# A change to a kernel

A Trainium2 kernel in raw Bass. Each change is traced through the code before it is run; then its result is given, and at the end why.

## The inputs

From the reference program:

~~~python
D_MODEL = 1024
BATCH = 1
SEQ = 512
DEPTH = 1
HEAD_DIM = 128
HEADS_PER_GROUP = 4
DILATION_GROUPS = ((128, 1), (512, 4), (2048, 16))
N_GROUPS = 3
ATT_WIDTH = HEADS_PER_GROUP * HEAD_DIM
QKV_WIDTH = N_GROUPS * ATT_WIDTH
BAND_BLOCK = 128
LRU_WIDTH = D_MODEL
LRU_BLOCKS = 16
LRU_BLOCK_DIM = LRU_WIDTH // LRU_BLOCKS
CONV_WIDTH = 4
LRU_C = 8.0
N_BRANCHES = 2
NORM_EPS = 1e-6
NEG_INF = -1e30
SPLIT_SIZES = (QKV_WIDTH, QKV_WIDTH, QKV_WIDTH, ATT_WIDTH, LRU_WIDTH, LRU_WIDTH, N_BRANCHES * D_MODEL)
IN_WIDTH = 3 * QKV_WIDTH + ATT_WIDTH + 2 * LRU_WIDTH + N_BRANCHES * D_MODEL
DEPTH_2 = 2
GRID_W = 64
CTX_LEN = 256
D_MIX = D_MODEL
N_MIXERS = 4
GROUP_W = D_MIX // N_MIXERS
N_PARTS = 10
D_IN = N_PARTS * GROUP_W
CONV_A_K = 31
DIFF_HEADS = 4
DIFF_DQK = GROUP_W // (2 * DIFF_HEADS)
DIFF_DV = 2 * DIFF_DQK
ROPE_HALF = DIFF_DQK // 2
ROPE_BASE = 10000.0
Q_BLOCK = 128
CHUNK = 128
SG_GROUPS = 4
SG_DIM = GROUP_W // SG_GROUPS
CONV_D_K = 3
D_FF = 4 * D_MODEL
def setup_inputs(seed=0):
    out = dict(first_inputs(seed))
    for name, value in second_inputs(seed + 1).items():
        if name != "x":
            out[name + "_2"] = value
    return out
def setup_inputs(seed=0):
    import zlib
    import numpy as np
    out = dict(_drawn_inputs(seed))
    spreads = {}
    factors = {'b_mod': 3.873,
     'g_pre': 3.011,
     'conv_b': 6.335,
     'b_rg': 60.387,
     'b_ig': 48.782,
     'g_post': 3.747,
     'conv_a_b_2': 8.0,
     'ln_a_g_2': 7.551,
     'ln_a_b_2': 64.0,
     'lam_q1_2': 4.619,
     'lam_k1_2': 6.512,
     'lam_q2_2': 8.0,
     'lam_k2_2': 8.0,
     'subln_g_2': 7.421,
     'sg_ln_g_2': 8.0,
     'sg_ln_b_2': 64.0,
     'sg_b_2': 7.877,
     'norm2_g_2': 4.059}
    for name, (base, spread) in spreads.items():
        noise = np.random.default_rng([zlib.crc32(name.encode()), seed]).standard_normal(out[name].shape)
        drawn = base * np.exp(spread * noise) if base else spread * noise
        out[name] = __import__('jax').numpy.asarray(drawn.astype(out[name].dtype))
    for name, factor in factors.items():
        out[name] = (out[name] * factor).astype(out[name].dtype)
    return out
~~~

## The kernel

This version passes the check below. Parts that the changes do not touch are left out, as marked.

~~~python
import math
from contextlib import ExitStack
import numpy as np
import concourse.bass as bass
from concourse import mybir
F32 = mybir.dt.float32
F32R = mybir.dt.float32r
ACT = mybir.ActivationFunctionType
ALU = mybir.AluOpType
AX_X = mybir.AxisListType.X
P = 128
D = 1024
KT = D // P
T = 512
# ... lines 15 to 19 left out
CW = 256
WF = KT * CW
L2 = 2
GW = 256
TAPS_A = 31
FF = 4096
NFB = FF // D
XPA = TX + 60
XPD = TX + 4
CONV_STEPS = 2 * TAPS_A
# ... lines 30 to 36 stand in the diff
C_MRG = C_GL + N_GL
C_PB = C_MRG + N_MRG
C_ATT = C_PB + N_PB
C_PA = C_ATT + 2 * N_ATT
C_WO = C_PA + N_PA
C_L = C_WO + N_WO
N_WIN, N_WOUT, N_FF = 10, 4, 8 * NFB
HANDED = (C_GL + 1, C_MRG + N_MRG + 1, C_ATT + 1)
N_L = N_WIN + N_WOUT + N_FF
N_CHUNKS = C_L + L2 * N_L
M1, M2 = 3 * KT, 6 * KT
# ... lines 48 to 67 stand in the diff
            take(C_L + N_WIN + N_WOUT + 8 * b + m_, 2 if m_ < 4 else 1)
    assert t == N_MV
    return slots
MV_SLOTS = mv_slots()
# ... lines 72 to 77 left out
VOFF, NV = {}, 0
for _n, _k in VECS:
    VOFF[_n] = (NV, _k)
    NV += _k
class Plan:
    def __init__(self, l):
        self.per = 5 if l == 0 else 4
        self.units = 4 * self.per
        self.cut = 3 * self.per
        self.u0 = 20 * l
        self.a, self.b = (6, 68) if l == 0 else (6, 65)
        self.v_t = 1
        self.mean, self.sums, self.spread, self.turn, self.mix = (53, 56, 57, 60, 62) if l == 0 else (44, 49, 52, 56, 59)
# ... lines 91 to 101 left out
class Map:
    def __init__(self, nc, base):
        self.nc, self.base = nc, ceil32(base)
    def at(self, name, shape, kb, dt=F32):
        n = 4
        for s in shape[1:]:
            n *= s
        assert self.base + int(kb * 1024) + n <= self.nc.sbuf_usable_end, name
        return self.nc.alloc_sbuf_tensor_at(name, list(shape), dt, offset=self.base + int(kb * 1024))
class Chain:
    def __init__(self, eng, sem):
        self.eng, self.sem, self.n = eng, sem, 0
    def link(self, ins):
        ins.then_inc(self.sem, 1)
# ... lines 116 to 130 stand in the diff
            sem(f"{name}_{x}") for x in ("scaled", "high", "shifted", "low"))
def tile(ap, i):
    return ap[:, bass.ds(i, 1), :].rearrange("p o t -> p (o t)")
def build(nc, wst, mst, cbt, vec, xin, cin, gst, cst, msk, rop, row, sgw, sgb, out):
    with ExitStack() as ctx:
# ... lines 136 to 147 stand in the diff
        mvc = m.at("mvc", [P, 2 * M2], 86.0625)
        consts = m.at("consts", [P, 4 * P], 86.5)
        ident, ones, perm = consts[:, 0:P], consts[:, P:2 * P], consts[:, 2 * P:3 * P]
        avg = consts[:, 3 * P:4 * P]
        small = m.at("small", [P, 512], 88.5)
        mask = m.at("mask", [P, 772], 90.5)
        hxh = m.at("hxh", [P, KT, T], 96, F32R)
        hxl = m.at("hxl", [P, KT, T], 112, F32R)
        def vcol(name, j=0, n=None):
            o, k = VOFF[name]
            return vecs[:, o + j:o + (k if n is None else j + n)]
        cols = [0]
        def scol(n):
# ... lines 161 to 168 stand in the diff
        sdx, rsx, sdq, rsq, epsc = scol(4), scol(4), scol(2), scol(2), scol(1)
        nmx, lsum, rsum = scol(2), scol(2), scol(2)
        mod2_0 = cols[0]
# ... lines 172 to 178 left out
        banks = ctx.enter_context(nc.psum_tensor("banks", [P, 8, 512], F32))
        acc = banks[:, 0:4, :].rearrange("p (c b) t -> p c (b t)", c=2)
        aux = banks[:, 4:8, :]
# ... lines 182 to 185 left out
        score = flat[:, 2560:4096]
        y_att = [flat[:, 2048 + 1024 * c:2048 + 1024 * c + TX] for c in range(2)]
# ... lines 188 to 193 stand in the diff
        gates = m.at("gates", [P, 2 * KT, T], 128)
        gate_a = gates[:, 0:KT, :]
        mv_sb = m.at("mv_sb", [P, D], 156)
        mix = gates[:, KT:2 * KT, :]
        uc = m.at("uc", [P, KT, T], 160)
# ... lines 199 to 202 left out
        r_, i_, tau, a_, z_, x_ = (lr[:, k, :] for k in range(6))
        wgate = m.at("wgate", [P, 2, 2 * P], 76)
# ... lines 205 to 212 stand in the diff
        nsq = m.at("nsq", [P, KT, T], 160)
        nt_ = m.at("nt_", [P, 2, T], 192)
# ... lines 215 to 250 left out
        fxl = m.at("fxl", [P, KT, T], 160, F32R)
        fch = m.at("fch", [P, KT, TC], 176, F32R)
# ... lines 253 to 259 stand in the diff
        mv_loaded = [sem(f"mv_loaded{s}") for s in range(MV_RING)]
        mv_used, mv_half = sem("mv_used"), sem("mv_half")
        ld_c1, ld_c2 = sem("ld_c1"), sem("ld_c2")
        acc_ready = [sem(f"acc_ready{c}") for c in range(2)]
        acc_free = [sem(f"acc_free{c}") for c in range(2)]
        silu_c = sem("silu_c")
        mod_cols = sem("mod_cols")
        dve_step = sem("dve_step")
# ... lines 268 to 274 stand in the diff
        SC = Side(sem, "c_norm", TC, aux[:, 0, 0:2], aux[:, 2, 0:TC], sdq, rsq, ntc)
        eps_set, coefs = sem("eps_set"), sem("coefs")
        ctx_part, x_part, ctx_free, x_free = (sem(x) for x in ("ctx_part", "x_part", "ctx_free", "x_free"))
        u_tap0 = sem("u_tap0")
        g_loaded = [sem(f"g_loaded{s}") for s in range(2)]
# ... lines 280 to 282 left out
        at_vt, at_vn, at_s, at_m, at_nm, at_e, at_p, at_t, at_pt, at_o, at_out = (
            sem(f"at_{x}") for x in ("vt", "vn", "s", "m", "nm", "e", "p", "t", "pt", "o", "out"))
# ... lines 285 to 288 left out
        ld_ctx, ld_vec = sem("ld_ctx"), sem("ld_vec")
# ... lines 290 to 295 left out
        m_mean, m_cen, m_sq, m_st, m_sd, m_rs, m_bc, m_t, m_fin, gelus = (
            sem(f"ln_{x}") for x in ("mean", "cen", "sq", "st", "sd", "rs", "bc", "t", "fin", "gelu"))
# ... lines 298 to 300 left out
        q_s, q_m, q_e, q_w, q_t, q_pt, q_o, q_on = (
            sem(f"diff_{x}") for x in ("s", "m", "e", "w", "t", "pt", "o", "on"))
        o_sq, o_var, o_sd, o_n, o_t = (sem(f"sub_{x}") for x in ("sq", "var", "sd", "n", "t"))
        sg_added = sem("sg_added")
# ... lines 305 to 311 stand in the diff
            n_ff.append(Norm(SX, True))
            c_mix.append(Norm(SC, True))
# ... lines 314 to 317 left out
        def attend(pe, hp):
            base = 8 * hp
            for c in range(2):
                pe.wait_ge(acc_free[c], C_ATT + (hp + 1) * N_ATT)
# ... lines 322 to 369 left out
        def attend_act(act, hp):
            base = 8 * hp
            def exps(u):
                act.wait_ge(at_nm, u + 1)
                act.activation(s_sb[:, u % 2, :], s_sb[:, u % 2, :], ACT.Exp, bias=nmx[:, u % 2:u % 2 + 1],
                               accum_out=lsum[:, u % 2:u % 2 + 1]).then_inc(at_e, 1)
# ... lines 376 to 422 left out
        def layer(pe, l, gemm, norm_sums, norm_spread, wait_low, weights, step):
# ... lines 424 to 426 left out
            nj = 6 if l == 0 else 4
# ... lines 428 to 444 left out
            def scores(v):
                h, j = v // p.per, v % p.per
                st = stack[h % 2]
# ... lines 448 to 671 left out
        def layer_act(act, l, split, norm_square, norm_root, norm_high, mod_shift):
# ... lines 673 to 760 left out
            def scaled(v):
# ... lines 762 to 764 left out
                for e in range(1 if j < 4 else 2):
                    ins = act.activation(onat[:, j + e, 64 * h:64 * h + 64], vals[:, 64 * e:64 * e + 64], ACT.Identity,
                                         scale=drs[:, z + 2 * e:z + 2 * e + 1])
# ... lines 768 to 923 left out
            if l == 0:
# ... lines 925 to 931 stand in the diff
                for k in range(KT):
                    norm_high(SX, n_mix[1], hxh, k, mod_shift(0, k, 0))
# ... lines 934 to 939 left out
        def layer_dve(dve, link, l, split, norm_inverse, norm_scale, modulate, modulation, coefficients):
# ... lines 941 to 943 left out
            nj = wx // P
# ... lines 945 to 958 left out
            def rotate(b):
                src, scale = qk[b], (QSCALE, 1.0)[b]
# ... lines 961 to 975 left out
            def conv(count):
                for _ in range(min(count, CONV_STEPS - taps[0])):
                    tap, c = taps[0] // 2, taps[0] % 2
# ... lines 979 to 982 left out
                    else:
                        dve.wait_ge(conv_step, CONV_STEPS * l + taps[0] - 1)
                        ins = dve.scalar_tensor_tensor(aconv[:, c, 0:wc], gpad[:, c, tap:tap + wc], w,
# ... lines 986 to 988 left out
            for j in range(5):
                n = base + j
                if j == 1:
                    dve.wait_ge(pads, l + 1)
                    for c in range(2):
                        dve.wait_ge(acc_free[c], n + 1)
                        for o, d, w in ((0, 15, T), (T, T + 45, TC))[:2 if two else 1]:
                            ins = dve.tensor_tensor(gpad[:, c, d:d + w], av[:, c, o:o + w], sigt[:, c, o:o + w], ALU.mult)
# ... lines 997 to 1160 left out
            def residual(t, c, part, segs, done):
                for z in segs:
# ... lines 1163 to 1165 left out
                    ins = dve.scalar_tensor_tensor(x_, acc[:, c, o:o + w], small[:, bass.ds(2 * t + g0, 1)], x_,
# ... lines 1167 to 1199 left out
            def ff(b, end=False):
                for i in range(2):
                    for s in range(2):
                        n = 8 * b + (base + 2 * i + s)
                        for c in range(2):
# ... lines 1205 to 1211 left out
                            ins = dve.tensor_tensor(fxl[:, t, :], fsq[:, c, 0:T], fxh[:, t, :].bitcast(F32), ALU.subtract)
                            if two:
                                ins = dve.tensor_tensor(fcl[:, t, :], fsq[:, c, T:TX], fch[:, t, :].bitcast(F32),
# ... lines 1215 to 1218 left out
                for i in range(4):
# ... lines 1220 to 1240 left out
                    if end and two and i == 2:
                        ff_modulation(b, 7)
                        dve.wait_ge(mv_used, N_MV)
            for b in range(NFB):
                ff(b, end=(b == NFB - 1))
        @block.sync
        def _(sync):
# ... lines 1248 to 1263 stand in the diff
                else:
                    sync.wait_ge(x_done, KT)
                sync.dma_start(x_dram[l], xT[:]).then_inc(x_kept, 16)
# ... lines 1267 to 1289 left out
            def bring_back(l, part):
# ... lines 1291 to 1293 left out
                sync.dma_start(xT[:, k, :], x_dram[l][:, k, :]).then_inc(x_back[part], 16)
                if part and l == 0:
                    sync.dma_start(cT[:], cin).then_inc(x_back[1], 16)
            for n in range(N_CHUNKS):
                if n == C_L + N_WIN + N_WOUT:
# ... lines 1299 to 1310 stand in the diff
                if l >= 0 and j == 3:
                    keep_qk(l, 1)
# ... lines 1313 to 1317 left out
            for k in range(KT):
                sync.wait_ge(x_done, KT + k + 1)
                sync.dma_start(out[:, k, :], xT[:, k, :]).then_inc(stored, 16)
            sync.wait_ge(stored, 16 * KT)
        @block.gpsimd
        def _(pool):
# ... lines 1324 to 1330 stand in the diff
                    pool.wait_ge(SC.shifted, KT * q.m + k + 1)
                    pool.tensor_tensor(hcl[:, k, :], ntc[:, k % 3, :], hch[:, k, :].bitcast(F32), ALU.subtract
                                       ).then_inc(SC.low, 1)
# ... lines 1334 to 1340 stand in the diff
            pool.wait_ge(atl_done, 4)
            pool.dma_start(cT[:], cin).then_inc(ld_ctx, 16)
            add_square(SX, n_post, nsq, 1)
# ... lines 1344 to 1367 left out
        def _(pe):
            def gemm(n, s, rhs, first=False, ready=None, between={}, order=tuple(range(KT)), at=None):
                weights(n)
                steps = [(k, c) for k in order for c in range(2)] if ready else \
                    [(k, c) for c in range(2) for k in order]
                for k, c in steps:
# ... lines 1374 to 1387 stand in the diff
                pe.wait_ge(d.squared, KT * (q.i + 1))
                for j in range(d.nj):
                    last = pe.matmul(d.st[:, j:j + 1], sq[:, slot, j * P:(j + 1) * P], ones[:, 0:1], start=False,
                                     stop=True, skip_group_check=True)
                last.then_inc(d.summed, 1)
# ... lines 1393 to 1396 left out
                                     start=True, stop=True)
                last.then_inc(d.spread, 1)
# ... lines 1399 to 1409 stand in the diff
                        last = pe.matmul(o, w[:, k, c, :], r[part][:, k, :],
                                         start=(k == order[0] and w is wh and part == 0),
# ... lines 1412 to 1422 stand in the diff
                    pe.wait_ge(lru_ri, 2 * j)
                for g in range(2):
                    last = pe.matmul(aux[:, 1 + g, :], wgate[:, j % 2, g * P:(g + 1) * P], tile(uc, j),
# ... lines 1426 to 1428 left out
            for j in range(N_PB):
                gemm(C_PB + j, j % 2, [(bh, bl, 0, T)], at=own_bank,
                     ready=None if j else lambda k: pe.wait_ge(lru_lo, k + 1))
            for hp in range(2):
# ... lines 1433 to 1445 stand in the diff
                    if c < 2:
                        pe.wait_ge(acc_free[c], n)
# ... lines 1448 to 1454 left out
                    last.then_inc(pa_ready if c < 2 else acc_ready[c % 2], 1)
# ... lines 1456 to 1477 left out
            for l in range(L2):
                layer(pe, l, gemm, norm_sums, norm_spread, wait_low, weights, step)
            norm_sums(SX, n_fin, nsqf)
            norm_spread(SX, n_fin)
# ... lines 1482 to 1500 stand in the diff
                act.wait_ge(d.summed, q.i + 1)
                act.activation(d.sd, d.st, ACT.Sqrt, bias=epsc, scale=1.0 / D).then_inc(d.rooted, 1)
            def norm_high(d, q, hi, k, shift):
                act.wait_ge(d.scaled, KT * q.m + k + 1)
                act.activation(hi[:, k, :], d.nt[:, k % 3, :], ACT.Identity, bias=shift).then_inc(d.high, 1)
                if d is SC:
                    act.wait_ge(d.high, KT * q.m + k + 1)
                    act.activation(d.nt[:, k % 3, :], d.nt[:, k % 3, :], ACT.Identity, bias=shift).then_inc(d.shifted, 1)
# ... lines 1509 to 1542 stand in the diff
                    for c in range(2):
                        act.wait_ge(acc_ready[c], 2 * i + s + C_GL + 1)
                        act.activation(tile(sg, 4 * i + 2 * s + c), own_bank(s, c), ACT.Silu
# ... lines 1546 to 1548 left out
            def merged(j):
                for c in range(2):
                    act.wait_ge(acc_ready[c], C_MRG + j + 1)
                    if j == N_MRG - 1:
                        act.wait_ge(mv_used, MV_SLOTS[C_MRG - 1][-1] + 1)
# ... lines 1554 to 1628 left out
            for l in range(L2):
                layer_act(act, l, split, norm_square, norm_root, norm_high, mod_shift)
        @block.vector
        def _(dve):
# ... lines 1633 to 1648 stand in the diff
                        if t > M1:
                            dve.wait_ge(mv_half, t - M1)
                        dve.scalar_tensor_tensor(out, w, 1.0, c2[:, 0], ALU.mult, ALU.mult,
                                                 accum_out=mvc[:, col:col + 1]).then_inc(mv_half, 1)
                        dve.scalar_tensor_tensor(w, w, 1.0, c2[:, 1], ALU.mult, ALU.mult,
                                                 accum_out=mvc[:, col + 1:col + 2]).then_inc(mv_used, 1)
            def norm_inverse(d, q):
                dve.wait_ge(d.rooted, q.i + 1)
                dve.reciprocal(d.rs, d.sd).then_inc(d.inverted, 1)
            def norm_scale(d, q, src, k, scale):
                if k == 0:
                    dve.wait_ge(d.spread, q.i + 1)
                if k >= 3:
                    dve.wait_ge(d.low, KT * q.m + k - 2)
                dve.scalar_tensor_tensor(d.nt[:, k % 3, :], src[:, k, :], scale, d.bc, ALU.mult, ALU.mult
                                         ).then_inc(d.scaled, 1)
            def norm_low(d, q, hi, lo, k, shift):
                dve.wait_ge(d.high, KT * q.m + k + 1)
                dve.scalar_tensor_tensor(lo[:, k, :], d.nt[:, k % 3, :], shift, hi[:, k, :].bitcast(F32),
                                         ALU.add, ALU.subtract).then_inc(d.low, 1)
# ... lines 1669 to 1679 left out
            def coefficients(l):
                link(dve.tensor_tensor(mod2, mvc[:], vcol(f"ada_b{l}"), ALU.add))
                for i, g in enumerate(("n1g", "n2g")):
                    o = 2 * KT * (3 * i + 1)
# ... lines 1684 to 1696 stand in the diff
            link(dve.tensor_tensor(l_z, l_z, l_e, ALU.mult))
            link(dve.tensor_tensor(l_z2, l_z, l_z, ALU.mult))
            link(dve.tensor_scalar(l_q, l_z2, 1.0 / 19, None, ALU.mult))
            for d in range(17, 1, -2):
                link(dve.scalar_tensor_tensor(l_q, l_q, 1.0 / d, l_z2, ALU.add, ALU.mult))
            link(dve.scalar_tensor_tensor(l_q, l_q, 1.0, l_z, ALU.add, ALU.mult))
# ... lines 1703 to 1744 stand in the diff
                dve.wait_ge(lru_ta, 2 * j + 2)
                link(dve.tensor_tensor(z_, a_, a_, ALU.mult))
                dve.scalar_tensor_tensor(z_, z_, 1.0, tau, ALU.add, ALU.mult).then_inc(lru_z, 1)
# ... lines 1748 to 1753 left out
                dve.tensor_tensor(tile(bl, j), x_, tile(bh, j).bitcast(F32), ALU.subtract).then_inc(lru_lo, 1)
            split(C_MRG + N_MRG + 1)
            for i in range(0, N_PB // 2):
                for s in range(2):
                    for c in range(2):
                        dve.wait_ge(acc_ready[c], 2 * i + s + C_PB + 1)
                        g = tile(gates, 4 * i + (KT + 2 * s + c))
                        dve.tensor_tensor(g, own_bank(s, c), g, ALU.mult).then_inc(acc_free[c], 1)
                    split(2 * i + s + C_PB + 2)
                    modulation(MV_SLOTS[2 * i + s + C_PB])
            for hp in range(2):
                n0 = C_ATT + hp * N_ATT
                for i in range(0, N_ATT // 2 - 1):
                    for s in range(2):
                        n = 2 * i + s + n0
# ... lines 1769 to 1784 stand in the diff
                dve.tensor_tensor(atl[:, k, :], att[:, k, :], ath[:, k, :].bitcast(F32), ALU.subtract
                                  ).then_inc(atl_done, 1)
            for j in range(N_PA):
                for c in range(4):
                    t = 4 * j + c
                    dve.wait_ge(pa_ready if c < 2 else acc_ready[c % 2], 2 * j + c + 1 if c < 2 else C_PA + j + 1)
                    ins = dve.tensor_tensor(nt_[:, t % 2, :], acc[:, c % 2, 0:T], gate_a[:, t, :], ALU.mult)
                    ins.then_inc(pa_free if c < 2 else acc_free[c % 2], 1)
                    dve.wait_ge(pa_free if c < 2 else acc_free[c % 2], 2 * j + c + 1 if c < 2 else C_PA + j + 1)
                    dve.tensor_tensor(mix[:, t, :], mix[:, t, :], nt_[:, t % 2, :], ALU.add).then_inc(mix_done, 1)
# ... lines 1795 to 1798 left out
            for j in range(N_WO):
                n = C_WO + j
                for c in range(2):
                    dve.wait_ge(SX.squared, KT * n_post.i + 2 * j + c + 1)
# ... lines 1803 to 1806 left out
                if j == 1:
                    norm_inverse(SC, c_mix[0])
# ... lines 1809 to 1814 stand in the diff
                    if k > 1:
                        dve.wait_ge(x_done, k - 1)
                    dve.scalar_tensor_tensor(nt_[:, k % 2, :], o32[:, k, :], r1[:, k:k + 1], SX.bc, ALU.mult, ALU.mult
# ... lines 1818 to 1839 left out
def layout(inp):
# ... lines 1841 to 1844 left out
    for hp in range(2):
# ... lines 1846 to 1862 left out
    cbt = [np.broadcast_to(r, (P, D)) for r in (inp["c"][0], inp["c_2"][0], inp["c_ctx_2"])]
# ... lines 1864 to 1879 left out
    gst = np.zeros((KT, P, 2, P), np.float32)
# ... lines 1881 to 1897 left out
def tables():
    ident = np.eye(P, dtype=np.float32)
    ones = np.ones((P, P), np.float32)
# ... lines 1901 to 1904 left out
    cst = np.concatenate([ident, ones, perm, np.full((P, P), 1.0 / GW, np.float32)], 1)
# ... lines 1906 to 1911 left out
    msk = np.concatenate([band, np.zeros((P, 1)), g1, g2], 1).astype(np.float32)
# ... lines 1913 to 1933 left out
~~~

## The check

Each version is built for the chip and then run in the instruction-level simulator with its race detector on. The run must end, and the outputs must be finite and agree with the reference within bounds. A version can fail by a data race, a semaphore race, a deadlock, NaN or inf, wrong values, a read of memory that it has not written, or a refusal by the build. The simulator fills memory that was never written with NaN and refuses most reads of bytes that still belong to an earlier tile.

## Change 1, to the kernel above

~~~diff
--- before.py
+++ after.py
@@ -30,7 +30,6 @@
 QSCALE = 32 ** -0.5
 W_IN_ORDER = (0, 1, 2, 3, 4, 6, 5, 8, 9, 7)
 Y_ORDER = (4, 5, 6, 7, 0, 1, 2, 3)
-N_SMALL = 3 * 16
 N_U, N_GL, N_MRG, N_PB, N_ATT, N_PA, N_WO = 4, 4, 8, 4, 10, 2, 4
 C_U = 0
 C_GL = C_U + N_U
@@ -48,20 +47,25 @@
 N_MV = M1 + L2 * M2
 MV_RING = 3
 W_RING = 3
+N_FIRST = 3
+def w_place(n):
+    return n if n < 5 else n % W_RING
+def mv_tile(t):
+    return t // 2 + (0 if t % 2 else KT) if t < 2 * KT else t
 def mv_slots():
     slots, t = {}, 2 * KT
     def take(n, count):
         nonlocal t
         slots[n] = range(t, t + count)
         t += count
-    for n in range(C_U, C_U + N_U):
-        take(n, 2)
     for n in range(C_GL, C_GL + N_GL):
         take(n, 3)
     for n in range(C_PB, C_PB + N_PB):
         take(n, 3)
     for n in range(C_ATT, C_ATT + N_ATT - 2):
         take(n, 3)
+    for n in range(C_ATT + N_ATT, C_ATT + 2 * N_ATT - 2):
+        take(n, 1)
     assert t == M1 + M2
     for b in range(NFB):
         for m_ in range(8):
@@ -116,15 +120,16 @@
         self.n += 1
         self.eng.wait_ge(self.sem, self.n)
 class Norm:
-    def __init__(self, side, modulates):
-        self.i, self.m = side.norms, side.modulating
+    def __init__(self, side, modulates, added=True):
+        self.i, self.m, self.a = side.norms, side.modulating, (KT - 2) * side.adding
         side.norms += 1
         side.modulating += modulates
+        side.adding += added
 class Side:
     def __init__(self, sem, name, w, st, bc, sd, rs, nt):
         self.w, self.nj = w, w // P
         self.st, self.bc, self.sd, self.rs, self.nt = st, bc, sd, rs, nt
-        self.norms = self.modulating = 0
+        self.norms = self.modulating = self.adding = 0
         self.squared, self.added, self.summed, self.rooted, self.inverted, self.spread = (
             sem(f"{name}_{x}") for x in ("squared", "added", "summed", "rooted", "inverted", "spread"))
         self.scaled, self.high, self.shifted, self.low = (
@@ -136,12 +141,15 @@
         m = Map(nc, nc.sbuf_base)
         def sem(name):
             return ctx.enter_context(nc.semaphore(name))
-        raw = [m.at(f"raw{s}", [P, WF], 8 * s) for s in range(W_RING)]
-        wlo = [m.at(f"wlo{s}", [P, WF], 8 * s, F32R) for s in range(W_RING)]
-        whi = [m.at(f"whi{s}", [P, WF], 24 + 8 * s, F32R) for s in range(2)]
+        raw_f = m.at("raw_f", [P, N_FIRST, WF], 0)
+        wlo_f = m.at("wlo_f", [P, N_FIRST, WF], 0, F32R)
+        whi_f = m.at("whi_f", [P, N_FIRST, WF], 24, F32R)
+        raw = [raw_f[:, s, :] for s in range(N_FIRST)] + [m.at(f"raw{s}", [P, WF], kb) for s, kb in ((3, 136), (4, 184))]
+        wlo = [wlo_f[:, s, :] for s in range(N_FIRST)] + [m.at(f"wlo{s}", [P, WF], kb, F32R) for s, kb in ((3, 136), (4, 184))]
+        whi = [whi_f[:, s, :] for s in range(N_FIRST)] + [m.at("whi3", [P, WF], 144, F32R)]
         c2b = m.at("c2b", [P, 2, D], 40)
         mvr = m.at("mvr", [P, MV_RING, D], 48)
-        c1b = m.at("c1b", [P, D], 176)
+        c1b = m.at("c1b", [P, D], 200)
         xT = m.at("xT", [P, KT, T], 60)
         cT = m.at("cT", [P, KT, TC], 76)
         vecs = m.at("vecs", [P, NV], 84)
@@ -161,8 +169,7 @@
             cols[0] += n
             return small[:, cols[0] - n:cols[0]]
         mod1 = scol(24)
-        a1, r1 = scol(8), scol(8)
-        sp0 = cols[0]
+        a1, a1_0, r1 = scol(8), scol(8), scol(8)
         sp, nsp = scol(8), scol(8)
         l_abs, l_e, l_z, l_z2, l_q, l_m = (scol(8) for _ in range(6))
         varc, sdc, rsc = scol(8), scol(8), scol(8)
@@ -188,6 +195,8 @@
         mv_ps = aux[:, 1:3, :].rearrange("p a b -> p (a b)")
         ps_st = aux[:, 3, 0:16]
         def own_bank(n, c):
+            if n in (2, 3):
+                return aux[:, 2 * c + n - 2, :]
             return acc[:, c, T * (n % 2):T * (n % 2) + T]
         auxf = aux.rearrange("p a b -> p (a b)")
         bcast = aux[:, 1:3, :].rearrange("p a b -> p (a b)")
@@ -205,8 +214,8 @@
         qkvg = m.at("qkvg", [P, 2 * N_ATT, T], 160)
         att = m.at("att", [P, 4, T], 76)
         vn = m.at("vn", [P, 12, P], 200)
-        s_sb = m.at("s_sb", [P, 2, 768], 48)
-        pt = m.at("pt", [P, 2, 768], 54)
+        s_sb = m.at("s_sb", [P, 2, 768], 60)
+        pt = m.at("pt", [P, 2, 768], 66)
         ath = m.at("ath", [P, 4, T], 160, F32R)
         atl = m.at("atl", [P, 4, T], 168, F32R)
         o32 = m.at("o32", [P, KT, T], 176)
@@ -253,7 +262,11 @@
         fcl = m.at("fcl", [P, KT, TC], 184, F32R)
         relu = m.at("relu", [P, 2, TX], 192)
         fsq = m.at("fsq", [P, 2, TX], 198)
-        ld_small = sem("ld_small")
+        ld_const, ld_mask = sem("ld_const"), sem("ld_mask")
+        ld_x = [sem(f"ld_x{i}") for i in range(2)]
+        w_first = [sem(f"w_first{k}") for k in range(4)]
+        first_hi, first_lo = sem("first_hi"), sem("first_lo")
+        w_next = [sem(f"w_next{s}") for s in range(2)]
         w_loaded = [sem(f"w_loaded{s}") for s in range(W_RING)]
         w_hi = sem("w_hi")
         w_lo = sem("w_lo")
@@ -268,7 +281,7 @@
         qk_dram = [nc.dram_tensor(f"qk_parts{l}", (4, 2, P, TX), F32, kind="Internal").ap() for l in range(L2)]
         x_dram = [nc.dram_tensor(f"x_kept{l}", (P, KT, T), F32, kind="Internal").ap() for l in range(L2)]
         qk_kept = [sem(f"qk_kept{b}") for b in range(2)]
-        x_kept = sem("x_kept")
+        x_kept, x_again = sem("x_kept"), sem("x_again")
         stacked = [sem(f"stacked{b}") for b in range(2)]
         x_back = [sem(f"x_back{b}") for b in range(2)]
         SX = Side(sem, "x_norm", T, aux[:, 3, 0:4], aux[:, 1, 0:T], sdx, rsx, ntx)
@@ -305,7 +318,7 @@
         f_relu, f_hi, f_sq, f_lo = (sem(f"ff_{x}") for x in ("relu", "hi", "sq", "lo"))
         qk_hi, qk_lo = sem("qk_hi"), sem("qk_lo")
         stored = sem("stored")
-        n_pre, n_post = Norm(SX, True), Norm(SX, False)
+        n_pre, n_post = Norm(SX, True, added=False), Norm(SX, False)
         n_mix, n_ff, c_mix, c_ff = [], [], [], []
         for l in range(L2):
             n_mix.append(Norm(SX, True))
@@ -925,7 +938,7 @@
                 for c in range(2):
                     act.wait_ge(x_free, c + 1)
                     if c:
-                        act.wait_ge(SX.added, (KT - 2) * n_mix[1].i + 1)
+                        act.wait_ge(SX.added, n_mix[1].a + 1)
                     act.activation(nsq3[:, 1 if c else KT - 2, :], xT[:, KT - 2 + c, :], ACT.Square).then_inc(SX.squared, 1)
                 norm_root(SX, n_mix[1])
                 act.wait_ge(coefs, 3)
@@ -1248,16 +1261,26 @@
             def load_mv(t):
                 if t >= MV_RING:
                     sync.wait_ge(mv_used, t - MV_RING + 1)
-                sync.dma_start(mvr[:, t % MV_RING, :], mst[t]).then_inc(mv_loaded[t % MV_RING], 16)
+                sync.dma_start(mvr[:, t % MV_RING, :], mst[mv_tile(t)]).then_inc(mv_loaded[t % MV_RING], 16)
             def load_w(n):
-                if n >= W_RING:
-                    sync.wait_ge(acc_ready[1], n - W_RING + 1)
+                sync.wait_ge(acc_ready[1], n - W_RING + 1)
                 sync.dma_start(raw[n % W_RING][:], wst[n]).then_inc(w_loaded[n % W_RING], 16)
             for t in range(2 * KT):
                 load_mv(t)
-                if t in (7, 11):
-                    load_w(t // 4 - 1)
-            load_w(2)
+                if t % 2:
+                    if t > 8:
+                        sync.wait_ge(first_hi, t // 2 - 3)
+                    f = slice(CW * (t // 2), CW * (t // 2) + CW)
+                    sync.dma_start(raw_f[:, :, f], wst[0:N_FIRST, :, f].rearrange("n p f -> p n f")).then_inc(w_first[t // 2 % 4], 16)
+            for n in (N_FIRST, N_FIRST + 1):
+                sync.dma_start(raw[n][:], wst[n]).then_inc(w_next[n - N_FIRST], 16)
+            sync.wait_ge(acc_ready[1], N_FIRST)
+            sync.dma_start(raw[5 % W_RING][:], wst[5]).then_inc(w_loaded[5 % W_RING], 16)
+            for v in range(2):
+                sync.dma_start(c2b[:, v, :], cbt[1 + v]).then_inc(ld_c2, 16)
+            for j in range(2):
+                sync.dma_start(wgate[:, j, :], gst[j]).then_inc(g_loaded[j], 16)
+            sync.dma_start(mask[:], msk).then_inc(ld_mask, 16)
             def keep_x(l):
                 if l:
                     sync.wait_ge(x_free, 2)
@@ -1299,12 +1322,15 @@
                     sync.wait_ge(y_lo, KT)
                     sync.dma_start(rows[:], row[1]).then_inc(ld_rows[1], 16)
                     sync.dma_start(rope[:], rop).then_inc(ld_rope[1], 16)
+                if n == C_PA:
+                    sync.wait_ge(at_out, 16)
+                    sync.dma_start(xT[:], xin).then_inc(x_again, 16)
                 l, j = divmod(n - C_L, N_L)
                 if l >= 0 and j == 0:
                     keep_x(l)
                 for t in MV_SLOTS.get(n, ()):
                     load_mv(t)
-                if n + W_RING < N_CHUNKS:
+                if 5 < n + W_RING < N_CHUNKS:
                     load_w(n + W_RING)
                 if l >= 0 and j == 2:
                     keep_qk(l, 0)
@@ -1324,7 +1350,7 @@
             def add_square(d, q, sq, k):
                 pool.wait_ge(d.squared, KT * q.i + k + 1)
                 if k > 1:
-                    pool.wait_ge(d.added, (KT - 2) * q.i + k - 1)
+                    pool.wait_ge(d.added, q.a + k - 1)
                 pool.tensor_tensor(sq[:, 0, :], sq[:, 0, :], sq[:, k, :], ALU.add).then_inc(d.added, 1)
             def context_low(q, turns=range(KT)):
                 for k in turns:
@@ -1334,7 +1360,6 @@
             def add_squares(d, q, sq):
                 for k in range(1, KT - 1):
                     add_square(d, q, sq, k)
-            add_squares(SX, n_pre, nsq)
             pool.wait_ge(at_out, 16)
             pool.dma_start(rope[:], rop).then_inc(ld_rope[0], 16)
             pool.dma_start(rows[:], row[0]).then_inc(ld_rows[0], 16)
@@ -1374,14 +1399,14 @@
                     if (c, k) in between:
                         between[c, k]()
                     if k == order[0] and not first:
-                        pe.wait_ge(acc_free[c], n if at is None or n in HANDED else n - 1)
+                        pe.wait_ge(acc_free[c], n if at is None or n in HANDED else n - 3 if n < 6 else n - 1)
                     if ready and c == 0:
                         ready(k)
                     last = step(n, s, k, c, rhs, order, at and (lambda r: at(n, c)))
                     if k == order[-1]:
                         last.then_inc(acc_ready[c], 1)
             def norm_sums(d, q, sq, slot=KT - 1):
-                pe.wait_ge(d.added, (KT - 2) * (q.i + 1))
+                pe.wait_ge(d.added, q.a + KT - 2)
                 for j in range(d.nj):
                     pe.matmul(d.st[:, j:j + 1], sq[:, 0, j * P:(j + 1) * P], ones[:, 0:1], start=(j == 0), stop=False,
                               skip_group_check=True)
@@ -1399,11 +1424,11 @@
             def wait_low(d, q, k):
                 pe.wait_ge(d.low, KT * q.m + k + 1)
             def weights(n):
-                pe.wait_ge(w_hi, n + 1)
-                pe.wait_ge(w_lo, n + 1)
+                pe.wait_ge(w_hi, n + 1 - N_FIRST)
+                pe.wait_ge(w_lo, n + 1 - N_FIRST)
             def step(n, s, k, c, rhs, order=(0, KT - 1), at=None):
                 wh = whi[s][:].rearrange("p (k c f) -> p k c f", k=KT, f=P)
-                wl = wlo[n % W_RING][:].rearrange("p (k c f) -> p k c f", k=KT, f=P)
+                wl = wlo[w_place(n)][:].rearrange("p (k c f) -> p k c f", k=KT, f=P)
                 for w, part in ((wh, 0), (wh, 1), (wl, 0)):
                     for r in rhs:
                         o = at(r) if at else acc[:, c, r[2]:r[2] + r[3]]
@@ -1412,11 +1437,25 @@
                                          stop=(k == order[-1] and w is wl))
                 return last
             HX = [(hxh, hxl, 0, T)]
-            pe.wait_ge(ld_small, N_SMALL)
-            norm_sums(SX, n_pre, nsq)
+            pe.wait_ge(ld_const, 16)
+            for k in range(KT):
+                pe.wait_ge(SX.squared, k + 1)
+                for j in range(SX.nj):
+                    last = pe.matmul(SX.st[:, j:j + 1], nsq[:, k, j * P:(j + 1) * P], ones[:, 0:1],
+                                     start=(k == 0 and j == 0), stop=(k == KT - 1), skip_group_check=True)
+            last.then_inc(SX.summed, 1)
             norm_spread(SX, n_pre)
-            for n in range(C_MRG):
-                gemm(n, n % 2, HX, first=(n < 2), ready=None if n else lambda k: wait_low(SX, n_pre, k), at=own_bank)
+            for k in range(KT):
+                pe.wait_ge(first_lo, k + 1)
+                wait_low(SX, n_pre, k)
+                for n in range(N_FIRST):
+                    for c in range(2):
+                        last = step(n, n, k, c, HX, at=lambda r: own_bank(n, c))
+                        if k == KT - 1:
+                            last.then_inc(acc_ready[c], 1)
+            gemm(N_FIRST, N_FIRST, HX, first=True, at=own_bank)
+            for n in range(N_FIRST + 1, C_MRG):
+                gemm(n, n % 2, HX, at=own_bank)
             for j in range(N_MRG):
                 pe.wait_ge(g_loaded[j % 2], 16 * (j // 2) + 16)
                 if j:
@@ -1433,13 +1472,12 @@
                 for i in range(0, N_ATT // 2):
                     for s in range(2):
                         gemm(C_ATT + hp * N_ATT + 2 * i + s, s, HX, at=own_bank)
-                pe.wait_ge(mv_used, M1 + M2)
+                pe.wait_ge(mv_used, MV_SLOTS[C_ATT + (hp + 1) * N_ATT - 3][-1] + 1)
                 attend(pe, hp)
             pe.wait_ge(atl_done, 4)
             for j in range(N_PA):
                 n = C_PA + j
-                pe.wait_ge(w_hi, n + 1)
-                pe.wait_ge(w_lo, n + 1)
+                weights(n)
                 wh = whi[n % 2][:].rearrange("p (k c f) -> p k c f", k=4, f=P)
                 wl = wlo[n % W_RING][:].rearrange("p (k c f) -> p k c f", k=4, f=P)
                 for c in range(4):
@@ -1482,19 +1520,18 @@
         @block.scalar
         def _(act):
             act.dma_start(c1b[:], cbt[0]).then_inc(ld_c1, 16)
+            act.dma_start(consts[:], cst).then_inc(ld_const, 16)
+            for i in range(2):
+                act.dma_start(xT[:, 4 * i:4 * i + 4, :], xin[:, 4 * i:4 * i + 4, :]).then_inc(ld_x[i], 16)
             act.dma_start(vecs[:], vec).then_inc(ld_vec, 16)
-            act.dma_start(xT[:], xin).then_inc(ld_small, 16)
-            act.dma_start(consts[:], cst).then_inc(ld_small, 16)
-            act.dma_start(mask[:], msk).then_inc(ld_small, 16)
-            for j in range(2):
-                act.dma_start(wgate[:, j, :], gst[j]).then_inc(g_loaded[j], 16)
-            for v in range(2):
-                act.dma_start(c2b[:, v, :], cbt[1 + v]).then_inc(ld_c2, 16)
             def split(n):
-                act.wait_ge(w_loaded[n % W_RING], 16 * (n // W_RING) + 16)
-                if n > 1:
-                    act.wait_ge(acc_ready[1], n - 1)
-                act.activation(whi[n % 2][:], raw[n % W_RING][:], ACT.Copy).then_inc(w_hi, 1)
+                if n < 5:
+                    act.wait_ge(w_next[n - N_FIRST], 16)
+                else:
+                    act.wait_ge(w_loaded[n % W_RING], 16 * ((n - 5) // W_RING) + 16)
+                if n > N_FIRST:
+                    act.wait_ge(acc_ready[1], n - 1 if n > 5 else n - 3)
+                act.activation(whi[n % 2 if n > N_FIRST else n][:], raw[w_place(n)][:], ACT.Copy).then_inc(w_hi, 1)
             def norm_square(d, src, sq, k):
                 act.activation(sq[:, k, :], src[:, k, :], ACT.Square).then_inc(d.squared, 1)
             def norm_root(d, q):
@@ -1509,34 +1546,47 @@
             def mod_shift(part, k, z):
                 o = mod2_0 + 2 * (3 * KT * part + k) + z
                 return small[:, o:o + 1]
+            def first_high(k):
+                f = slice(CW * k, CW * k + CW)
+                act.wait_ge(w_first[k % 4], 16 * (k // 4) + 16)
+                act.activation(whi_f[:, :, f], raw_f[:, :, f], ACT.Copy).then_inc(first_hi, 1)
+            def mod_column(k):
+                act.wait_ge(mv_used, 2 * k + 1)
+                act.activation(a1[:, k:k + 1], mvc[:, KT + k:KT + k + 1], ACT.Identity, bias=a1_0[:, k:k + 1],
+                               scale=vcol("g_pre", k, 1)).then_inc(mod_cols, 1)
+                act.wait_ge(mv_used, 2 * k + 2)
+                act.activation(mod1[:, k:k + 1], mvc[:, k:k + 1], ACT.Identity, bias=vcol("b_mod", k, 1)
+                               ).then_inc(mod_cols, 1)
             act.wait_ge(ld_c1, 16)
             act.activation(c1b[:], c1b[:], ACT.Silu).then_inc(silu_c, 1)
-            act.wait_ge(ld_small, N_SMALL)
+            for k in range(KT):
+                act.wait_ge(ld_x[k // 4], 16)
+                norm_square(SX, xT, nsq, k)
+            act.wait_ge(eps_set, 1)
+            norm_root(SX, n_pre)
+            first_high(0)
             act.wait_ge(ld_vec, 16)
+            act.wait_ge(eps_set, 2)
+            mod_column(0)
             for k in range(KT):
-                norm_square(SX, xT, nsq, k)
-            for s in range(2):
-                split(s)
+                act.wait_ge(mod_cols, 2 * k + 2)
+                norm_high(SX, n_pre, hxh, k, mod1[:, k:k + 1])
+                if k + 1 < KT:
+                    first_high(k + 1)
+                    mod_column(k + 1)
+            split(N_FIRST)
+            for n in range(N_U):
+                for c in range(2):
+                    t = 2 * n + c
+                    act.wait_ge(acc_ready[c], n + 1)
+                    act.activation(tile(uc, t), own_bank(n, c), ACT.Identity, bias=vcol("conv_b", t, 1),
+                                   scale=vcol("conv_w", 4 * t, 1)).then_inc(u_tap0, 1)
+                if n in (0, 2):
+                    split(4 + n // 2)
             act.activation(l_abs, vcol("lru"), ACT.Abs).then_inc(lru_e, 1)
             act.wait_ge(lru_e, 1)
             act.activation(l_e, l_abs, ACT.Exp, scale=-1.0).then_inc(lru_e, 1)
-            act.wait_ge(eps_set, 1)
-            norm_root(SX, n_pre)
-            act.wait_ge(mod_cols, 1)
-            for k in range(KT):
-                norm_high(SX, n_pre, hxh, k, mod1[:, k:k + 1])
-            for i in range(0, N_U // 2):
-                for s in range(2):
-                    for c in range(2):
-                        t = 2 * s + c
-                        act.wait_ge(acc_ready[c], 2 * i + s + 1)
-                        act.activation(tile(uc, 4 * i + t), own_bank(s, c), ACT.Identity,
-                                       bias=vecs[:, bass.ds(4 * i + (VOFF["conv_b"][0] + t), 1)],
-                                       scale=vecs[:, bass.ds(16 * i + (VOFF["conv_w"][0] + 4 * t), 1)]
-                                       ).then_inc(u_tap0, 1)
-                    split(2 * i + s + 2)
             act.wait_ge(ld_c2, 32)
-            act.wait_ge(mv_used, M1)
             act.activation(c2b[:], c2b[:], ACT.Silu).then_inc(silu_c, 1)
             for i in range(0, N_GL // 2):
                 for s in range(2):
@@ -1633,16 +1683,18 @@
             chain = Chain(dve, dve_step)
             link = chain.link
             def split(n):
-                r = n % W_RING
-                dve.wait_ge(w_hi, n + 1)
-                dve.tensor_tensor(wlo[r][:], raw[r][:], whi[n % 2][:].bitcast(F32), ALU.subtract).then_inc(w_lo, 1)
+                r = w_place(n)
+                dve.wait_ge(w_hi, n + 1 - N_FIRST)
+                dve.tensor_tensor(wlo[r][:], raw[r][:], whi[n % 2 if n > N_FIRST else n][:].bitcast(F32), ALU.subtract
+                                  ).then_inc(w_lo, 1)
             def modulation(tiles, out=mv_ps):
                 for t in tiles:
                     r = t % MV_RING
                     dve.wait_ge(mv_loaded[r], 16 * (t // MV_RING) + 16)
                     if t < M1:
+                        col = mv_tile(t)
                         dve.scalar_tensor_tensor(mvr[:, r, :], mvr[:, r, :], 1.0, c1b[:], ALU.mult, ALU.mult,
-                                                 accum_out=mvc[:, t:t + 1]).then_inc(mv_used, 1)
+                                                 accum_out=mvc[:, col:col + 1]).then_inc(mv_used, 1)
                     else:
                         col = 2 * ((t - M1) % M2)
                         w, c2 = mvr[:, r, :], c2b[:]
@@ -1684,13 +1736,50 @@
                     dve.scalar_tensor_tensor(coef[i], mod2[:, o:o + 2 * KT], 1.0, vcol(f"{g}{l}"), ALU.add, ALU.mult
                                              ).then_inc(coefs, 1)
                     dve.wait_ge(coefs, 2 * l + i + 1)
+            def first_low(k):
+                f = slice(CW * k, CW * k + CW)
+                dve.wait_ge(first_hi, k + 1)
+                dve.tensor_tensor(wlo_f[:, :, f], raw_f[:, :, f], whi_f[:, :, f].bitcast(F32), ALU.subtract
+                                  ).then_inc(first_lo, 1)
             dve.memset(epsc, EPS).then_inc(eps_set, 1)
             for c in range(2):
                 dve.memset(lam_p[:, c:c + 1], 0.0).then_inc(f_sq, 1)
             dve.wait_ge(silu_c, 1)
-            modulation(range(2 * KT))
-            for s in range(2):
-                split(s)
+            modulation(range(4))
+            dve.wait_ge(ld_vec, 16)
+            dve.scalar_tensor_tensor(a1_0, vcol("b_mod", KT, KT), 1.0, vcol("g_pre"), ALU.add, ALU.mult).then_inc(eps_set, 1)
+            norm_inverse(SX, n_pre)
+            first_low(0)
+            for k in range(KT):
+                dve.wait_ge(mod_cols, 2 * k + 1)
+                norm_scale(SX, n_pre, xT, k, a1[:, k:k + 1])
+                if k == 0:
+                    first_low(1)
+                elif k + 1 < KT:
+                    modulation((2 * k + 2,))
+                norm_low(SX, n_pre, hxh, hxl, k, mod1[:, k:k + 1])
+                if 0 < k < KT - 1:
+                    modulation((2 * k + 3,))
+                    first_low(k + 1)
+            split(N_FIRST)
+            def convolved(n):
+                for c in range(2):
+                    t = 2 * n + c
+                    dve.wait_ge(u_tap0, t + 1)
+                    for tap in range(1, 4):
+                        o = tile(uc, t)[:, tap:T]
+                        ins = dve.scalar_tensor_tensor(o, own_bank(n, c)[:, 0:T - tap], vcol("conv_w", 4 * t + tap, 1), o,
+                                                       ALU.mult, ALU.add)
+                        if tap < 3:
+                            link(ins)
+                        else:
+                            ins.then_inc(acc_free[c], 1)
+            convolved(0)
+            split(4)
+            convolved(1)
+            convolved(2)
+            split(5)
+            convolved(3)
             dve.wait_ge(lru_e, 2)
             link(dve.tensor_scalar(l_z2, l_e, 2.0, None, ALU.add))
             link(dve.reciprocal(l_z, l_z2))
@@ -1703,42 +1792,14 @@
             link(dve.tensor_scalar(l_m, vcol("lru"), -8.0, 0.0, ALU.mult, ALU.max))
             link(dve.scalar_tensor_tensor(sp, l_q, 16.0, l_m, ALU.mult, ALU.add))
             dve.tensor_scalar(nsp, sp, -1.0, None, ALU.mult).then_inc(lru_sp, 1)
-            dve.wait_ge(ld_vec, 16)
-            dve.wait_ge(mv_used, 2 * KT)
-            link(dve.tensor_tensor(mod1[:, 0:2 * KT], mvc[:, 0:2 * KT], vcol("b_mod", 0, 2 * KT), ALU.add))
-            dve.scalar_tensor_tensor(a1, mod1[:, KT:2 * KT], 1.0, vcol("g_pre"), ALU.add, ALU.mult
-                                     ).then_inc(mod_cols, 1)
-            norm_inverse(SX, n_pre)
-            dve.wait_ge(mod_cols, 1)
-            for k in range(KT + 1):
-                if k < KT:
-                    norm_scale(SX, n_pre, xT, k, a1[:, k:k + 1])
-                if k > 0:
-                    norm_low(SX, n_pre, hxh, hxl, k - 1, mod1[:, k - 1:k])
-            for i in range(N_U // 2):
-                for s in range(2):
-                    for c in range(2):
-                        t = 2 * s + c
-                        dve.wait_ge(u_tap0, 4 * i + t + 1)
-                        for tap in range(1, 4):
-                            o = tile(uc, 4 * i + t)[:, tap:T]
-                            ins = dve.scalar_tensor_tensor(
-                                o, own_bank(s, c)[:, 0:T - tap], vecs[:, bass.ds(16 * i + (VOFF["conv_w"][0] + 4 * t + tap), 1)],
-                                o, ALU.mult, ALU.add)
-                            if tap < 3:
-                                link(ins)
-                            else:
-                                ins.then_inc(acc_free[c], 1)
-                    split(2 * i + s + 2)
-                    modulation(MV_SLOTS[2 * i + s])
-            dve.wait_ge(mv_used, M1)
-            link(dve.tensor_tensor(mod1[:, 2 * KT:3 * KT], mvc[:, 2 * KT:3 * KT], vcol("b_mod", 2 * KT, KT), ALU.add))
-            dve.tensor_tensor(r1, mod1[:, 2 * KT:3 * KT], vcol("g_post"), ALU.mult).then_inc(mod_cols, 1)
             dve.wait_ge(silu_c, 2)
             for i in range(0, N_GL // 2):
                 for s in range(2):
                     split(2 * i + s + C_GL + 2)
                     modulation(MV_SLOTS[2 * i + s + C_GL], mv_sb[:])
+            dve.wait_ge(mv_used, M1)
+            link(dve.tensor_tensor(mod1[:, 2 * KT:3 * KT], mvc[:, 2 * KT:3 * KT], vcol("b_mod", 2 * KT, KT), ALU.add))
+            dve.tensor_tensor(r1, mod1[:, 2 * KT:3 * KT], vcol("g_post"), ALU.mult).then_inc(mod_cols, 1)
             for j in range(N_MRG):
                 if j:
                     split(C_MRG + j + 1)
@@ -1769,16 +1830,17 @@
                         dve.wait_ge(acc_ready[1], n + 1)
                         dve.tensor_copy(tile(qkvg, 4 * i + 2 * s + 1), own_bank(n, 1)).then_inc(acc_free[1], 1)
                         split(n + 2)
-                        if hp == 0:
-                            modulation(MV_SLOTS[n])
+                        modulation(MV_SLOTS[n])
                 n = n0 + N_ATT - 2
                 dve.wait_ge(acc_ready[1], n + 1)
                 dve.tensor_copy(qkvg[:, 2 * (N_ATT - 2) + 1, :], own_bank(n, 1)).then_inc(acc_free[1], 1)
                 split(n + 2)
                 split(n + 3)
-                if hp == 0:
+                if hp:
                     dve.wait_ge(mv_used, M1 + M2)
                     coefficients(0)
+                else:
+                    dve.wait_ge(ld_mask, 16)
                 attend_dve(dve, link, hp)
             for k in range(4):
                 dve.wait_ge(ath_done, k + 1)
@@ -1809,6 +1871,7 @@
                 if j == 2:
                     modulate(SC, c_mix[0], cT, hch, hcl, 0, 1, turns=range(4, KT + 1))
             norm_inverse(SX, n_post)
+            dve.wait_ge(x_again, 16)
             dve.wait_ge(SX.spread, n_post.i + 1)
             for k in range(KT + 1):
                 if k < KT:
~~~

### Trace

1. Hunks in order.
- `N_SMALL` is removed. `N_FIRST`, `w_place` and `mv_tile` are added, and `mv_slots` is redistributed.
- `Norm` and `Side` get an `adding` count.
- Weight slots 0 to 2 become `raw_f`, `wlo_f` and `whi_f`. Slots 3 and 4 sit at 136 and 184 KB, `whi3` at 144, and `c1b` at 200.
- `a1_0` is added and `sp0` removed. `own_bank` gives aux banks for n 2 and 3.
- `s_sb` and `pt` move to 60 and 66, over `xT`.
- New semaphores appear: `ld_const`, `ld_mask`, `ld_x`, `w_first`, `w_next`, `first_hi`, `first_lo`, `x_again`.
- Sync loads weights 0 to 2 in k slices, then 3, 4 and 5, then `c2b`, `wgate` and `mask`. It reloads x at `C_PA`.
- Pool drops its first square sum.
- PE sums squares directly, runs three gemms interleaved, and changes its thresholds.
- ACT and DVE preludes are rebuilt, and hp 1 gains modulation.

2. Slot arithmetic. `mv_slots` starts at 16. GL takes 12 (16..27), PB 12 (28..39), ATT hp 0 takes 24 (40..63) and hp 1 takes 8 (64..71). The end is 72, and M1 + M2 = 24 + 48 = 72. The assert holds.

3. Bytes. `raw_f` covers 0..24 and `whi_f` 24..48, so whi slot 2 lies on `c2b` (40..48). Can the `c2b` load hit live weights? Sync first does `wait_ge(acc_ready[1], N_FIRST)`. The third increment is gemm 2's last matmul at c=1, issued after its c=0. Matmuls complete in program order, so slot 2 is free.
`raw3` (136..144) and `whi3` (144..152) lie in `gates` and miss `mv_sb` at 156. The merge stores into `gates` wait for `acc_ready` 9, past gemm 3. `raw4` at 184..192 misses `nsq` and `uc` (160..176). The places of `ntx` and `lr` are left out.

4. Prelude, first trips. ACT squares x after `ld_x`. PE waits `squared` k+1 and accumulates. Start is only at k=0, j=0, so the other columns overwrite on cleared bits. `summed` reaches 1. `norm_root` needs `eps_set` 1, DVE's first memset.
DVE runs tiles 0..3. `mv_tile(0)`=8 and `mv_tile(1)`=0, so column k's scale comes first and its shift second. `mod_column(0)` waits `mv_used` 1, then 2, which matches. It also waits `eps_set` 2, and `a1_0` = (b+1)g gives a1 = mvc·g + (b+1)g, the old formula.

5. Can the prelude deadlock?
- k=0: DVE waits `mod_cols` 1, scales, and needs `first_hi` 2 for `first_low(1)`. ACT gives it after `norm_high(0)`, which needs only `scaled` 1. Slice 1 is sent at t=3, behind `mv_used` 1.
- k=3: ACT's `first_high(4)` needs `w_first[0]` 32. Sync sends it at t=9 after `mv_used` 7 (tile 6, done in trip 2) and `first_hi` 1.
- k=6: `first_high(7)` needs t=15, so `mv_used` 13. Tile 12 was done in trip 5, and tiles 14 and 15 come in trip 6.
- k=7 needs `mod_cols` 15, then `high` 8. ACT's last column waits `mv_used` 16, which trip 6 supplies.

No cycle forms. DMAs k and k+4 share a semaphore, but the `first_hi` wait puts the second behind the first one's full 16.

6. PE interleave. gemms 0 and 1 use four acc banks; gemm 2 uses aux 0 and 2. Every group has its own bank, so `start` clears nothing foreign. DVE still reads `bc` in aux 1, another bank. gemm 3 writes aux 1 and 3 with `first=True`. PE has by then waited `low` 8, after the last `bc` read, and the root's read of aux 3 lies further back.

7. Weight rings.
- `split(4)` overwrites whi 0 after `acc_ready[1]` 1; `split(5)` overwrites whi 1 after 2; `split(6)` waits 5, gemm 4's count.
- `w_place` gives 5→2, 6→0, 7→1. `load_w(6)` runs at n=3 and waits 4; `load_w(8)` waits 6, gemm 5's count.
- `w_loaded` expects 16 for 5, 6 and 7 and 32 for 8, as sent.
- `w_hi` for n=3 is 1, equal to n+1−3. `gemm(N_FIRST, N_FIRST, ...)` picks `whi[3]`, and n=4 picks 0, as split writes.

8. `acc_free`. gemm 4 waits n−3 = 1, from `convolved(0)`. Is gemm 5's wait of 2 confused by ACT's Silu increment racing DVE's convolutions? It does not wait 2: `HANDED` holds `C_GL + 1` = 5, so it waits 5. That is four DVE increments plus ACT's for gemm 4, and ACT's next needs gemm 5. Only the full set meets it. The same count shows that `convolved(3)` has left the aux banks before merge writes them. gemm 6 waits 5 for gemm 4's bank.

9. ACT/DVE order here. ACT does n=0, `split(4)`, n=1, n=2, `split(5)`, n=3. DVE does 0, `split(4)`, 1, 2, `split(5)`, 3. `split(5)` needs weight 5, sent after `acc_ready` 3. All advance. DVE reads each bank after `u_tap0`, so the two engines never read it together.

10. `mvc` reuse. In GL, tiles 24..27 write columns 0..7, while r1 still needs 16..23. These stay whole until r1 after the loop. Columns 0..7 were last read by ACT before `high` 8, which DVE awaited. `c2b` is read from t=24, after `silu_c` 2. `mv_sb` over mix's last tiles is guarded in `merged` by `MV_SLOTS[7]` end + 1 = 28.

11. Attention. Tiles 64..71 now run in hp 1 with out in aux 1 and 2, under `score`. Before hp 1's `attend`, PE waits `MV_SLOTS[37][-1] + 1` = 72; for hp 0, 64. In the other direction, DVE's first hp 1 tile follows `acc_ready[1]` 31 and `split(32)`, whose `w_hi` comes from ACT after its hp 0 attention. `mvr` (48..60) no longer meets `s_sb` (60..66). `c1b` meets `vn` at 200, but its last reader is tile 23. `mask` is awaited by DVE in hp 0.

12. x reload. `s_sb` and `pt` destroy `xT` at 60..72. Sync waits `at_out` 16 at n=40, then sends x. DVE waits `x_again` before the output trips. PA weights 40..42 are already sent, so sync's pause blocks nobody. `xT`'s prelude readers ended at `low` 8. The consuming lines are partly left out.

13. Square sums. n_pre adds nothing, so n_post has a=0. Pool waits q.a+k−1, PE waits q.a+6, and the layer's wait uses `n_mix[1].a`. `squared` still counts 8 per norm. Other waits on `added`, if any, are in left-out lines.

14. Operands. Three-dimensional slices with unit inner step, per-partition scale and bias on ACT, and SBUF outputs are ordinary forms. `a1_0` adds 8 of 512 columns in `small`. The removed `mv_used` wait on ACT guarded no bytes of `c2b`, whose own load is awaited.

15. Weighing. No fault was followed to an end. The riskiest new access is gemm 5's reuse of an acc bank beside mixed releases, closed by `HANDED` making it wait 5. Next is the `xT` overlay, closed by `dve.wait_ge(x_again, 16)`. The remaining doubt is unseen placement near 184 and 200 KB. The forecast is a pass.

Verdict before the run: it passes the check (chance of passing: 77 in 100).

### Result

The version passed the check. It also gave the right result on a Trainium2 chip.

## Why change 1 passed

A near version failed with a data race:

~~~text
RaceCondition: Single-core race (core 0)
WRITE(s_sb_80) without proper synchronization with prior op WRITE(mvr_58) that updates mv_loaded1 to 352, but this WRITE only waited on mv_loaded1 >= 336. The prior op is SDMA packets on HWDGE queue of SP (qSPDynamicHW) engines 0,1,2,3,4,5,6,7,8,9,10,11,12,13,14,15 (#107 on engine 0).
Prior Instruction I-337 :  SP DMACopy wait:S[mv_used]>=62 out=[dt.float32@mvr_58_set+1024:[[3072, 128], [1, 1024]]] in=[dt.float32@in_mst_set+8388608:[[1024, 128], [1, 1024]]] queue=qSPDynamicHW mode=Copy oob_is_err=True cce_op=AluOpType.bypass single_packet=False ant_dge_precooked=True  update:S[mv_loaded1]+=16
[cut]
~~~

From that version to this one:

~~~diff
--- before.py
+++ after.py
@@ -215,6 +215,6 @@
         att = m.at("att", [P, 4, T], 76)
         vn = m.at("vn", [P, 12, P], 200)
-        s_sb = m.at("s_sb", [P, 2, 768], 48)
-        pt = m.at("pt", [P, 2, 768], 54)
+        s_sb = m.at("s_sb", [P, 2, 768], 60)
+        pt = m.at("pt", [P, 2, 768], 66)
         ath = m.at("ath", [P, 4, T], 160, F32R)
         atl = m.at("atl", [P, 4, T], 168, F32R)
@@ -282,5 +282,5 @@
         x_dram = [nc.dram_tensor(f"x_kept{l}", (P, KT, T), F32, kind="Internal").ap() for l in range(L2)]
         qk_kept = [sem(f"qk_kept{b}") for b in range(2)]
-        x_kept = sem("x_kept")
+        x_kept, x_again = sem("x_kept"), sem("x_again")
         stacked = [sem(f"stacked{b}") for b in range(2)]
         x_back = [sem(f"x_back{b}") for b in range(2)]
@@ -1323,4 +1323,7 @@
                     sync.dma_start(rows[:], row[1]).then_inc(ld_rows[1], 16)
                     sync.dma_start(rope[:], rop).then_inc(ld_rope[1], 16)
+                if n == C_PA:
+                    sync.wait_ge(at_out, 16)
+                    sync.dma_start(xT[:], xin).then_inc(x_again, 16)
                 l, j = divmod(n - C_L, N_L)
                 if l >= 0 and j == 0:
@@ -1869,4 +1872,5 @@
                     modulate(SC, c_mix[0], cT, hch, hcl, 0, 1, turns=range(4, KT + 1))
             norm_inverse(SX, n_post)
+            dve.wait_ge(x_again, 16)
             dve.wait_ge(SX.spread, n_post.i + 1)
             for k in range(KT + 1):
~~~

The place most open to failure is the attention scratch. `take(n, 1)` now gives `C_ATT + N_ATT` = 30 and the next seven chunks tiles 64..71. The Sync loop sends tile 64 at n = 30, after `load_w(32)` has waited for `acc_ready[1]` 30, so it can land during attention of hp 0. It goes to slot 64 % 3 = 1 of `mvr`, at 52..56 KB.

In the near version `s_sb` was at 48..54 KB. The message shows that pair: the source offset 8388608 / 131072 is tile 64, sent on `mv_used` >= 62 and raising `mv_loaded1` to 352. The `s_sb` write was behind only 336, the count of tile 61. The rule, from the message, is that a write over a DMA's destination must be ordered behind that DMA's completion, shown here by its full count.

Here `m.at("s_sb", [P, 2, 768], 60)` and `pt` at 66 end at 72, clear of `mvr` (48..60). They destroy part of `xT`. `sync.wait_ge(at_out, 16)` holds the reload until the attention of hp 0 and hp 1 is over, and `dve.wait_ge(x_again, 16)` holds the output trips.

Before the change no tile was in flight: all ended in hp 0, and PE waited `mv_used` M1 + M2 = 72 before `attend`.

The trace in hindsight. Steps 11 and 12 decided it: "`mvr` (48..60) no longer meets `s_sb` (60..66)", then the reload and its wait. Step 15 ranked that overlay second, behind gemm 5's bank, though the near version broke at the scratch placement that this overlay replaces. Step 11 never asked when tile 64's load lands, which is what makes the move necessary. Step 12 is false in "PA weights 40..42": `N_PA` is 2, so PA has 40 and 41, and 42 is `C_WO`; all three are sent by then. Step 11 guessed at left-out ACT lines in "whose `w_hi` comes from ACT after its hp 0 attention". Steps 3 and 13 rested on left-out places and waits. The pass settles the doubt near 184 and 200 KB and the unseen `added` waits, for the simulator; the chip's right result is reported separately.

To carry over. When prefetches are moved to a later phase, check which scratch buffers share their ring's bytes while the loads are in flight. If the scratch is moved over a live input, check that the input is reloaded after the scratch's last use and awaited before its next read.
